# Conformer convolution block with squared-ReLU feed-forward and RMS norms, channels on partitions

A Trainium2 kernel in Tile, and a series of changes to it. Each change is traced through the code, then its result is given.

Channels lie on the 128 partitions and the 512 tokens on the free axis, and every pointwise or feed-forward matmul is three products of high and low halves (`wh`, `wl`, `xh`, `xl`) summed in PSUM. Weight pieces arrive by DMA into four `wr` slots and are split into `wh` and `wl` tiles by ScalarE plus VectorE or GpSimd. Each `pw1` call fills two banks, `glu` gates them, and the 31 depthwise taps are shared out over ScalarE with GpSimd, VectorE and, for the last block, TensorE. Layer norm follows, and the second pointwise matmul and the feed-forward run in groups of four banks, with column sums and scale broadcasts done by small matmuls. TensorE follows code order throughout, the `manual_schedule(engines=ordered)` blocks fix the order on VectorE, ScalarE and GpSimd, and tile slots and data dependences order the rest.

## The reference

~~~python
import jax, jax.numpy as jnp
from jax import lax
import numpy as np
D_MODEL = 2048
BATCH = 1
SEQ = 512
DEPTH = 1
N_MIXERS = 2
GRID_W = 64
N_HEADS = 16
HEAD_DIM = D_MODEL // N_HEADS
WIN_H_MAX = 8
WIN_W = 16
CONV_WIDTH = 31
D_FF = 4 * D_MODEL
N_CONV_LAYERS = (DEPTH + N_MIXERS - 1) // N_MIXERS
N_NA_LAYERS = DEPTH // N_MIXERS
NORM_EPS = 1e-5
kernel_name = "hybrid_conformer_natten_encoder"
def rms_norm(x, g):
    xf = x.astype(jnp.float32)
    y = xf * lax.rsqrt(jnp.mean(xf * xf, axis=-1, keepdims=True) + NORM_EPS)
    return (y * g.astype(jnp.float32)).astype(x.dtype)
def layer_norm(x, g, b):
    xf = x.astype(jnp.float32)
    mu = jnp.mean(xf, axis=-1, keepdims=True)
    xc = xf - mu
    y = xc * lax.rsqrt(jnp.mean(xc * xc, axis=-1, keepdims=True) + NORM_EPS)
    return (y * g.astype(jnp.float32) + b.astype(jnp.float32)).astype(x.dtype)
def conformer_conv(h, w_pw1, b_pw1, w_dw, b_dw, ln_g, ln_b, w_pw2, b_pw2):
    u = h @ w_pw1 + b_pw1
    a, gate = jnp.split(u, 2, axis=-1)
    u = a * jax.nn.sigmoid(gate)
    u = lax.conv_general_dilated(
        u, w_dw[:, None, :], window_strides=(1,),
        padding=[(CONV_WIDTH // 2, CONV_WIDTH // 2)],
        dimension_numbers=("NWC", "WIO", "NWC"),
        feature_group_count=D_MODEL) + b_dw
    u = jax.nn.silu(layer_norm(u, ln_g, ln_b))
    return u @ w_pw2 + b_pw2
def neighbourhood_attention(h, w_qkv, b_qkv, rpb, w_o, b_o):
    bsz, t, _ = h.shape
    rows = t // GRID_W
    kh = min(WIN_H_MAX, rows)
    qkv = (h @ w_qkv + b_qkv).reshape(bsz, rows, GRID_W, 3, N_HEADS, HEAD_DIM)
    q = qkv[:, :, :, 0] * (HEAD_DIM ** -0.5)
    k = qkv[:, :, :, 1]
    v = qkv[:, :, :, 2]
    row_ids = jnp.arange(rows, dtype=jnp.int32)
    row_start = jnp.clip(row_ids - kh // 2, 0, rows - kh)
    col_ids = jnp.arange(GRID_W, dtype=jnp.int32)
    col_start = jnp.clip(col_ids - WIN_W // 2, 0, GRID_W - WIN_W)
    col_idx = col_start[:, None] + jnp.arange(WIN_W, dtype=jnp.int32)[None, :]
    col_bias_idx = col_idx - col_ids[:, None] + (WIN_W - 1)
    rpb_cols = rpb[:, :, col_bias_idx]
    def row_block(r):
        rs = row_start[r]
        q_r = lax.dynamic_index_in_dim(q, r, axis=1, keepdims=False)
        k_band = lax.dynamic_slice_in_dim(k, rs, kh, axis=1)
        v_band = lax.dynamic_slice_in_dim(v, rs, kh, axis=1)
        k_win = k_band[:, :, col_idx]
        v_win = v_band[:, :, col_idx]
        row_bias_idx = rs + jnp.arange(kh, dtype=jnp.int32) - r + (WIN_H_MAX - 1)
        bias = jnp.transpose(rpb_cols[:, row_bias_idx], (0, 2, 1, 3))
        s = jnp.einsum("bqhd,biqjhd->bhqij", q_r, k_win) + bias[None]
        p = jax.nn.softmax(
            s.astype(jnp.float32).reshape(bsz, N_HEADS, GRID_W, kh * WIN_W), axis=-1)
        p = p.reshape(s.shape).astype(v.dtype)
        return jnp.einsum("bhqij,biqjhd->bqhd", p, v_win)
    o = lax.map(row_block, row_ids)
    o = jnp.moveaxis(o, 0, 1).reshape(bsz, t, D_MODEL)
    return o @ w_o + b_o
def sq_relu_mlp(h, w_up, w_down):
    return jnp.square(jax.nn.relu(h @ w_up)) @ w_down
def setup_inputs(seed: int = 0) -> dict:
    key = jax.random.key(seed)
    ks = jax.random.split(key, 24)
    def nrm(k, shape, scale):
        return jax.random.normal(k, shape, jnp.float32) * scale
    d = D_MODEL
    return {
        "x": nrm(ks[0], (BATCH, SEQ, d), 1.0),
        "norm_mix_g": 1.0 + nrm(ks[1], (DEPTH, d), 0.02),
        "norm_ffn_g": 1.0 + nrm(ks[2], (DEPTH, d), 0.02),
        "final_norm_g": 1.0 + nrm(ks[3], (d,), 0.02),
        "conv_w_pw1": nrm(ks[4], (N_CONV_LAYERS, d, 2 * d), d ** -0.5),
        "conv_b_pw1": nrm(ks[5], (N_CONV_LAYERS, 2 * d), 0.02),
        "conv_w_dw": nrm(ks[6], (N_CONV_LAYERS, CONV_WIDTH, d), CONV_WIDTH ** -0.5),
        "conv_b_dw": nrm(ks[7], (N_CONV_LAYERS, d), 0.02),
        "conv_ln_g": 1.0 + nrm(ks[8], (N_CONV_LAYERS, d), 0.02),
        "conv_ln_b": nrm(ks[9], (N_CONV_LAYERS, d), 0.02),
        "conv_w_pw2": nrm(ks[10], (N_CONV_LAYERS, d, d), d ** -0.5),
        "conv_b_pw2": nrm(ks[11], (N_CONV_LAYERS, d), 0.02),
        "na_w_qkv": nrm(ks[12], (N_NA_LAYERS, d, 3 * d), d ** -0.5),
        "na_b_qkv": nrm(ks[13], (N_NA_LAYERS, 3 * d), 0.02),
        "na_rpb": nrm(ks[14], (N_NA_LAYERS, N_HEADS, 2 * WIN_H_MAX - 1, 2 * WIN_W - 1), 0.1),
        "na_w_o": nrm(ks[15], (N_NA_LAYERS, d, d), d ** -0.5),
        "na_b_o": nrm(ks[16], (N_NA_LAYERS, d), 0.02),
        "ffn_w_up": nrm(ks[17], (DEPTH, d, D_FF), d ** -0.5),
        "ffn_w_down": nrm(ks[18], (DEPTH, D_FF, d), D_FF ** -0.5),
    }
def reference(x, norm_mix_g, norm_ffn_g, final_norm_g,
              conv_w_pw1, conv_b_pw1, conv_w_dw, conv_b_dw, conv_ln_g, conv_ln_b,
              conv_w_pw2, conv_b_pw2,
              na_w_qkv, na_b_qkv, na_rpb, na_w_o, na_b_o,
              ffn_w_up, ffn_w_down):
    h = x
    for i in range(DEPTH):
        j = i // N_MIXERS
        hn = rms_norm(h, norm_mix_g[i])
        if i % N_MIXERS == 0:
            h = h + conformer_conv(hn, conv_w_pw1[j], conv_b_pw1[j], conv_w_dw[j],
                                   conv_b_dw[j], conv_ln_g[j], conv_ln_b[j],
                                   conv_w_pw2[j], conv_b_pw2[j])
        else:
            h = h + neighbourhood_attention(hn, na_w_qkv[j], na_b_qkv[j], na_rpb[j],
                                            na_w_o[j], na_b_o[j])
        h = h + sq_relu_mlp(rms_norm(h, norm_ffn_g[i]), ffn_w_up[i], ffn_w_down[i])
    return rms_norm(h, final_norm_g)
_drawn_inputs = setup_inputs
def setup_inputs(seed=0):
    import zlib
    import numpy as np
    out = dict(_drawn_inputs(seed))
    spreads = {}
    factors = {'norm_mix_g': 4.394,
     'norm_ffn_g': 3.32,
     'final_norm_g': 8.683,
     'conv_b_pw1': 4.394,
     'conv_ln_g': 4.199,
     'conv_ln_b': 4.88,
     'conv_b_pw2': 3.203,
     'conv_b_dw': 7.13}
    for name, (base, spread) in spreads.items():
        noise = np.random.default_rng([zlib.crc32(name.encode()), seed]).standard_normal(out[name].shape)
        drawn = base * np.exp(spread * noise) if base else spread * noise
        out[name] = __import__('jax').numpy.asarray(drawn.astype(out[name].dtype))
    for name, factor in factors.items():
        out[name] = (out[name] * factor).astype(out[name].dtype)
    return out
~~~

## The kernel

This version passes the check below.

~~~python
from contextlib import ExitStack
import concourse.bass as bass
import concourse.tile as tile
from concourse import mybir
from concourse.masks import make_identity
from concourse._compat import with_exitstack
F32 = mybir.dt.float32
F32R = mybir.dt.float32r
AF = mybir.ActivationFunctionType
ALU = mybir.AluOpType
PSUM = bass.MemoryType.PSUM
P = 128
T = 512
D = 2048
DFF = 8192
NK = D // P
CW = 31
HALF = CW // 2
UW = T + CW - 1
EPS = 1e-5
C_GMIX, C_GFFN, C_GFIN, C_BA, C_BG, C_BDW, C_LNG, C_LNB, C_BPW2 = (16 * i for i in range(9))
HT = T // 2
EDGE = HT + 16
POOL_TAPS = [5, 6] * 7 + [9]
LAST_POOL, LAST_PE = (8, 9), (7, 8)
PE_TAPS = max(LAST_PE)
PRE = 2
SQ_ENG = "AAPAAPAAPAAPAAPA"
SHIFT_FROM = 4
WARM = 12
X_AT = (1, 2, 4)
PE_AT = (2, 4)
SPLIT_AT = (1, 4)
TAIL = (20, 6, 4, 2, 3)
LN_AT = ((0, 2, 1), (0, 3, 0), (0, 3, 2))
FF_CHUNK = 1024
FIN_POOL = (3, 7)
@with_exitstack
def conformer_layer(ctx: ExitStack, tc: tile.TileContext, xT, vecs, wdw, w1, w2, wup, wdn, outT):
    nc = tc.nc
    const = ctx.enter_context(tc.tile_pool(name="const", bufs=1))
    acts = ctx.enter_context(tc.tile_pool(name="acts", bufs=1))
    wpool = ctx.enter_context(tc.tile_pool(name="wpool", bufs=4))
    pp = ctx.enter_context(tc.tile_pool(name="pp", bufs=1, space=PSUM))
    ctx.enter_context(tc.manual_schedule(engines={mybir.EngineType.PE}))
    vec = const.tile([P, 144], F32, name="vec")
    wd = const.tile([P, NK, CW], F32, name="wd")
    ones = const.tile([P, P], F32, name="ones")
    nc.vector.memset(ones, 1.0)
    ident = const.tile([P, P], F32, name="ident")
    make_identity(nc, ident)
    tiny = const.tile([P, 1], F32, name="tiny")
    nc.scalar.activation(out=tiny, in_=ones[:, 0:1], func=AF.Sigmoid)
    invd = const.tile([P, 2], F32, name="invd")
    nc.vector.memset(invd[:, 0:1], 1.0 / D)
    nc.vector.memset(invd[:, 1:2], -1.0 / D)
    nmean = const.tile([P, P], F32, name="nmean")
    nc.vector.memset(nmean, -1.0 / P)
    mhalf = const.tile([P, 4], F32, name="mhalf")
    nc.vector.memset(mhalf, -0.5)
    def col(base, k):
        return vec[:, base + k : base + k + 1]
    pieces = []
    w1v = w1.rearrange("(k p) (s c) -> p s k c", p=P, s=2)
    for j in range(NK):
        for k in range(0, NK, 4):
            pieces.append((w1v[:, :, k : k + 4, j * P : (j + 1) * P], [P, 2, 4, P]))
    n_p1 = len(pieces)
    def wide(w, r0, c0):
        pieces.append((w[r0 : r0 + 2 * P, c0 : c0 + 512].rearrange("(k p) c -> p k c", p=P), [P, 2, 512]))
    for g in range(4):
        for k in range(0, NK, 2):
            wide(w2, k * P, g * 512)
    for c in range(DFF // FF_CHUNK):
        for g in range(FF_CHUNK // 512):
            for k in range(0, NK, 2):
                wide(wup, k * P, c * FF_CHUNK + g * 512)
        for g in range(4):
            for k in range(0, FF_CHUNK // P, 2):
                wide(wdn, c * FF_CHUNK + k * P, g * 512)
    raws, prepped = {}, {}
    state = {"raw": 0, "prep": 0}
    def fetch(upto):
        while state["raw"] < min(upto, len(pieces)):
            i = state["raw"]
            src, shape = pieces[i]
            r = wpool.tile(shape, F32, tag="wr", name=f"wr{i}")
            if len(shape) == 4:
                for s in range(2):
                    nc.sync.dma_start(out=r[:, s], in_=src[:, s])
            else:
                nc.sync.dma_start(out=r, in_=src)
            raws[i] = r
            state["raw"] += 1
    def split_hi(i):
        shape = pieces[i][1]
        r = raws[i]
        pool, bufs = (ph1, 1) if i == n_p1 else (wpool, 4)
        hi = pool.tile(shape, F32R, tag="wh", name=f"wh{i}", bufs=bufs)
        lo = pool.tile(shape, F32R, tag="wl", name=f"wl{i}", bufs=bufs)
        prepped[i] = (hi, lo)
        nc.scalar.copy(out=hi, in_=r)
    def split_lo(i, eng):
        r = raws.pop(i)
        hi, lo = prepped[i]
        eng.tensor_tensor(out=lo, in0=r, in1=hi.bitcast(F32), op=ALU.subtract)
    def prep(upto):
        fetch(upto + 2)
        while state["prep"] < min(upto, len(pieces)):
            i = state["prep"]
            state["prep"] += 1
            if i:
                split_hi(i)
                split_lo(i, nc.gpsimd if 1 < i < n_p1 else nc.vector)
                continue
            shape = pieces[i][1]
            r = raws.pop(i)
            hi, lo = (wpool.tile(shape, F32R, tag=t, name=f"{t}{i}") for t in ("wh", "wl"))
            for h in range(2):
                nc.scalar.copy(out=hi[:, h], in_=r[:, h])
                nc.vector.tensor_tensor(out=lo[:, h], in0=r[:, h], in1=hi[:, h].bitcast(F32), op=ALU.subtract)
            prepped[i] = (hi, lo)
    def mm3(out, wh, wl, xh, xl, start, stop, **kw):
        nc.tensor.matmul(out, lhsT=wh, rhs=xh, start=start, stop=False, **kw)
        nc.tensor.matmul(out, lhsT=wh, rhs=xl, start=False, stop=False, **kw)
        nc.tensor.matmul(out, lhsT=wl, rhs=xh, start=False, stop=stop, **kw)
    banks_of = {"mm": 4, "x": 3, "y": 1}
    def bank(tag, name):
        return pp.tile([P, T], F32, tag=tag, name=name, bufs=banks_of[tag])
    def diag(r, name, pool):
        n = r.shape[1]
        dg = pool.tile([P, 4, P], F32, tag="diag", name=f"dg_{name}", bufs=2 if pool is ph1 else 1)[:, 0:n]
        nc.vector.tensor_tensor(
            out=dg,
            in0=ident[:, None, :].to_broadcast([P, n, P]),
            in1=r[:, :, None].to_broadcast([P, n, P]),
            op=ALU.mult,
        )
        return dg
    def spread(dg, out, start=True):
        nc.tensor.matmul(
            out, lhsT=ones, rhs=dg.rearrange("p a b -> p (a b)"), start=start, stop=True, skip_group_check=True
        )
        return out
    def colsum(b, c0, parts, t0, n, first, last, neg=0):
        for i, part in enumerate(parts):
            for t in range(n):
                nc.tensor.matmul(
                    b[:, c0 + t : c0 + t + 1],
                    lhsT=part[:, t0 + t * P : t0 + (t + 1) * P],
                    rhs=invd[:, neg : neg + 1],
                    start=first and i == 0 and t == 0,
                    stop=last and i == len(parts) - 1,
                    skip_group_check=True,
                )
    def rms_scale(b, name, pool, n=4):
        ms = pool.tile([P, n], F32, tag=f"ms{n}", name=f"ms_{name}", bufs=2)
        nc.vector.tensor_scalar_add(out=ms, in0=b[:, 0:n], scalar1=EPS)
        r = pool.tile([P, n], F32, tag=f"rr{n}", name=f"rr_{name}", bufs=2)
        nc.gpsimd.tensor_tensor(out=r, in0=ms, in1=mhalf[:, 0:n], op=ALU.pow)
        return diag(r, name, pool)
    p1 = ExitStack()
    ph1 = p1.enter_context(tc.tile_pool(name="ph1", bufs=2, reuse_waits="tile"))
    warm = bank("y", "warm")
    for _ in range(WARM):
        nc.tensor.matmul(warm[:, 0:P], lhsT=ones, rhs=ones, start=True, stop=True)
    xg = [ph1.tile([P, 4, T], F32, tag=f"v{g}", name=f"x{g}", bufs=1) for g in range(4)]
    def load_x(k, n):
        nc.sync.dma_start(
            out=xg[k // 4][:, k % 4 : k % 4 + n, :],
            in_=xT[k * P : (k + n) * P].rearrange("(k p) t -> p k t", p=P),
        )
    nc.scalar.dma_start(out=vec, in_=vecs)
    load_x(0, 1)
    fetch(1)
    load_x(1, 1)
    load_x(2, 2)
    load_x(4, 2)
    fetch(2)
    load_x(6, 2)
    load_x(8, 4)
    fetch(3)
    load_x(12, 4)
    fetch(4)
    nc.sync.dma_start(out=wd, in_=wdw)
    ubuf = [ph1.tile([P, UW], F32, tag=f"u{i}", name=f"u{i}", bufs=1) for i in range(3)]
    for u in ubuf:
        nc.gpsimd.memset(u[:, 0:HALF], 0.0)
        nc.gpsimd.memset(u[:, HALF + T : UW], 0.0)
    def x_of(k):
        return xg[k // 4][:, k % 4, :]
    def split_scaled(pool, tag, name, src, g):
        hi = pool.tile([P, T], F32R, tag=tag[0], name=f"{name}h", bufs=1)
        lo = pool.tile([P, T], F32R, tag=tag[1], name=f"{name}l", bufs=1)
        nc.scalar.activation(out=hi, in_=src, func=AF.Copy, scale=g)
        nc.vector.scalar_tensor_tensor(
            out=lo, in0=src, scalar=g, in1=hi.bitcast(F32), op0=ALU.mult, op1=ALU.subtract
        )
        return hi, lo
    ah, al = [None] * NK, [None] * NK
    ssp = bank("x", "ssx")
    ss = ph1.tile([P, T], F32, tag="S", name="ss", bufs=1)
    for k in range(NK):
        if k % 4 == 2 or k == 0:
            prep(min((k + 2) // 4 + 1, 4))
        ah[k], al[k] = split_scaled(acts, (f"a{2 * k}", f"a{2 * k + 1}"), f"hx{k}", x_of(k), col(C_GMIX, k))
    for k in range(NK):
        sq = ph1.tile([P, T], F32, tag=("sq", "vt", "pc")[k % 3], name=f"sqx{k}")
        eng = SQ_ENG[k]
        if eng == "A":
            nc.scalar.activation(out=sq, in_=x_of(k), func=AF.Square)
        else:
            (nc.gpsimd if eng == "P" else nc.vector).tensor_mul(out=sq, in0=x_of(k), in1=x_of(k))
        if k == 0:
            nc.vector.tensor_copy(out=ssp, in_=sq)
        else:
            nc.vector.tensor_add(out=ss if k == NK - 1 else ssp, in0=sq, in1=ssp)
    def pw1(j, t0=0, n=T, more=False, hooks=None):
        pa, pg = bank("mm", f"pa{j}_{t0}")[:, 0:n], bank("mm", f"pg{j}_{t0}")[:, 0:n]
        for k in range(0, NK, 4):
            i = 4 * j + k // 4
            prep(min(i + 4, n_p1))
            wh, wl = prepped[i] if more else prepped.pop(i)
            for kk in range(4):
                if hooks and k + kk in hooks:
                    hooks[k + kk]()
                xh, xl = ah[k + kk][:, t0 : t0 + n], al[k + kk][:, t0 : t0 + n]
                for s, b in ((0, pa), (1, pg)):
                    mm3(b, wh[:, s, kk], wl[:, s, kk], xh, xl, k + kk == 0, k + kk == NK - 1)
        return pa, pg
    vg = [None] * 4
    box = {}
    def glu(j, pa, pg, t0=0):
        n = pa.shape[1]
        tg = ph1.tile([P, T], F32, tag="tg", name=f"tg{j}_{t0}", bufs=1)[:, 0:n]
        if j < PRE:
            nc.vector.tensor_mul(out=tg, in0=pg, in1=box["rmix"])
            pg = tg
        nc.scalar.activation(out=tg, in_=pg, func=AF.Sigmoid, bias=col(C_BG, j))
        if j < PRE:
            ta = ph1.tile([P, T], F32, tag="ta", name=f"ta{j}", bufs=1)
            nc.vector.tensor_mul(out=ta, in0=pa, in1=box["rmix"])
            pa = ta
        nc.vector.scalar_tensor_tensor(
            out=ubuf[j % 3][:, HALF + t0 : HALF + t0 + n],
            in0=pa,
            scalar=col(C_BA, j),
            in1=tg,
            op0=ALU.add,
            op1=ALU.mult,
        )
    def conv_parts(j, npool, t0=0, n=T, npe=0):
        u = ubuf[j % 3][:, t0 : t0 + n + CW - 1]
        vt = ph1.tile([P, T], F32, tag="vt", name=f"vt{j}_{t0}")[:, 0:n]
        if t0 == 0:
            box["chain"] = [bank("x", f"acc{j}_{i}") for i in range(2)]
        chain = [b[:, t0 : t0 + n] for b in box["chain"]]
        end = CW - npe
        pc = []
        def on_pool(c):
            pm = ph1.tile([P, T], F32, tag="pm", name=f"pm{j}_{t0}_{c}", bufs=3)[:, 0:n]
            if c == 0:
                nc.scalar.activation(
                    out=pm, in_=u[:, 0:n], func=AF.Identity, scale=wd[:, j, 0:1], bias=col(C_BDW, j)
                )
                pc.append(pm)
                return
            nc.scalar.activation(out=pm, in_=u[:, c : c + n], func=AF.Copy, scale=wd[:, j, c : c + 1])
            pn = ph1.tile([P, T], F32, tag="pc", name=f"pc{j}_{t0}_{c}")[:, 0:n]
            nc.gpsimd.tensor_add(out=pn, in0=pc[-1], in1=pm)
            pc.append(pn)
        def on_vector(c):
            acc = chain[(c - npool) % 2]
            src = acc
            if c == npool and j >= SHIFT_FROM:
                src = box["kb"][:, t0 : t0 + n]
            elif c < npool + 2:
                nc.vector.tensor_scalar_mul(out=acc, in0=u[:, c : c + n], scalar1=wd[:, j, c : c + 1])
                return
            nc.vector.scalar_tensor_tensor(
                out=acc if c < end - 1 else vt,
                in0=u[:, c : c + n],
                scalar=wd[:, j, c : c + 1],
                in1=src,
                op0=ALU.mult,
                op1=ALU.add,
            )
        def join():
            nc.vector.tensor_add(out=vt, in0=vt, in1=chain[(end - npool) % 2])
        return on_pool, on_vector, join, vt, pc
    def conv(j, npool):
        on_pool, on_vector, join, vt, pc = conv_parts(j, npool)
        for c in range(npool):
            on_pool(c)
        for c in range(npool, CW):
            on_vector(c)
        join()
        if j % 4 == 0:
            vg[j // 4] = ph1.tile([P, 4, T], F32, tag=f"v{j // 4}", name=f"v{j // 4}", bufs=1)
        nc.gpsimd.tensor_add(out=vg[j // 4][:, j % 4], in0=vt, in1=pc[-1])
    def conv_pe(acce, t0, n, i0, i1, npe):
        u = ubuf[(NK - 1) % 3]
        for i in range(i0, i1):
            c = CW - 1 - i
            nc.tensor.matmul(
                acce[:, t0 : t0 + n],
                lhsT=box["dgw"][:, i],
                rhs=u[:, t0 + c : t0 + c + n],
                start=i == 0,
                stop=i == npe - 1,
                skip_group_check=True,
            )
    def shift():
        box["kb"] = bank("y", "kb")
        nc.tensor.matmul(box["kb"], lhsT=nmean, rhs=vg[0][:, 0, :], start=True, stop=True)
    def sums(j):
        v = vg[j // 4][:, j % 4, :]
        if j < SHIFT_FROM:
            nc.vector.tensor_add(out=v, in0=v, in1=box["kb"])
        sq = ph1.tile([P, T], F32, tag="sq", name=f"sq{j}")
        nc.scalar.activation(out=sq, in_=v, func=AF.Square)
        box[j] = (v, sq)
        if j == NK - 2:
            return
        if j == 0:
            box["S"] = ph1.tile([P, T], F32, tag="S", name="S", bufs=1)
            box["Q"] = ph1.tile([P, T], F32, tag="Q", name="Q", bufs=1)
            nc.gpsimd.tensor_copy(out=box["S"], in_=v)
            nc.gpsimd.tensor_copy(out=box["Q"], in_=sq)
        else:
            nc.gpsimd.tensor_add(out=box["S"], in0=box["S"], in1=v)
            nc.gpsimd.tensor_add(out=box["Q"], in0=box["Q"], in1=sq)
    def x_sum():
        with tc.high_priority():
            b = bank("x", "cs_mix")
            colsum(b, 0, [ss], 0, 4, True, True)
            box["dg"] = rms_scale(b, "mix", ph1)
    def x_scale():
        with tc.high_priority():
            box["rbank"] = spread(box["dg"], bank("x", "sp_mix"))
            box["rmix"] = ph1.tile([P, T], F32, name="rmix", bufs=1)
            nc.scalar.copy(out=box["rmix"], in_=box["rbank"])
    for j in range(NK - 1):
        banks = pw1(j, hooks={X_AT[1]: x_sum, X_AT[2]: x_scale} if j == X_AT[0] else None)
        if j < PRE - 1:
            held = banks
            continue
        if j == PRE - 1:
            xn = ph1.tile([P, 3, T], F32, tag="xn", name="xn", bufs=1)
            for k in range(NK):
                t = xn[:, k % 3, :]
                if k % 2:
                    nc.gpsimd.tensor_mul(out=t, in0=x_of(k), in1=box["rmix"])
                else:
                    nc.vector.tensor_mul(out=t, in0=x_of(k), in1=box["rbank"])
                ah[k], al[k] = split_scaled(acts, (f"a{2 * k}", f"a{2 * k + 1}"), f"hn{k}", t, col(C_GMIX, k))
            if PRE == 2:
                glu(0, *held)
        glu(j, *banks)
        if j == 3:
            shift()
            for i in range(2):
                sums(i)
        if j >= 1:
            conv(j - 1, POOL_TAPS[j - 1])
            if j >= 3:
                sums(j - 1)
        if j == NK - 3:
            box["dgw"] = ph1.tile([P, PE_TAPS, P], F32, tag="xn", name="dgw", bufs=1)
            for i in range(PE_TAPS):
                c = CW - 1 - i
                nc.scalar.activation(out=box["dgw"][:, i], in_=ident, func=AF.Copy, scale=wd[:, NK - 1, c : c + 1])
    last = NK - 1
    halves = (slice(0, HT), slice(HT, T))
    banks_a = pw1(last, 0, EDGE, more=True)
    fetch(n_p1 + 5)
    state["prep"] = n_p1 + 5
    split_hi(n_p1)
    split_lo(n_p1, nc.vector)
    glu(last, *banks_a)
    conv(last - 1, POOL_TAPS[last - 1])
    sums(last - 1)
    banks_b = pw1(last, HT, HT)
    S, Q = box["S"], box["Q"]
    ordered = {mybir.EngineType.DVE, mybir.EngineType.Activation, mybir.EngineType.Pool}
    sqlast = ph1.tile([P, T], F32, tag="sq", name="sqlast")
    vlast = vg[last // 4][:, last % 4]
    mus = ph1.tile([P, T], F32, name="mus", bufs=1)
    sh = [acts.tile([P, T], F32R, tag=f"a{2 * k}", name=f"sh{k}") for k in range(NK)]
    sl = [acts.tile([P, T], F32R, tag=f"a{2 * k + 1}", name=f"sl{k}") for k in range(NK)]
    st = [{}, {}]
    def ln_sums(h):
        t0 = HT * h
        colsum(cols, 4 * h, [S, box[last - 1][0]], t0, 2, h == 0, False, 1)
        colsum(cols, 4 * h + 2, [Q, box[last - 1][1]], t0, 2, False, False)
    def ln_last(h):
        t0 = HT * h
        colsum(cols, 4 * h, [vlast], t0, 2, False, True, 1)
        colsum(cols, 4 * h + 2, [sqlast], t0, 2, False, True)
    def ln_square(h):
        nc.scalar.activation(out=sqlast[:, halves[h]], in_=vlast[:, halves[h]], func=AF.Square)
    def ln_diag_mean(h):
        st[h]["dm"] = diag(cols[:, 4 * h : 4 * h + 2], f"mu{h}", ph1)
    def ln_mean(h):
        b = rstd[:, 0:HT]
        spread(st[h]["dm"], b, h == 1)
        nc.scalar.copy(out=mus[:, halves[h]], in_=b)
    def ln_m2(h):
        st[h]["m2"] = ph1.tile([P, 2], F32, name=f"m2{h}", bufs=1)
        nc.scalar.activation(out=st[h]["m2"], in_=cols[:, 4 * h : 4 * h + 2], func=AF.Square)
    def ln_var(h):
        st[h]["var"] = ph1.tile([P, 2], F32, name=f"var{h}", bufs=1)
        nc.vector.tensor_sub(out=st[h]["var"], in0=cols[:, 4 * h + 2 : 4 * h + 4], in1=st[h]["m2"])
    def ln_guard(h):
        v = st[h]["var"]
        nc.vector.tensor_scalar(out=v, in0=v, scalar1=0.0, scalar2=EPS, op0=ALU.max, op1=ALU.add)
    def ln_power(h):
        st[h]["r"] = ph1.tile([P, 2], F32, name=f"lnr{h}", bufs=1)
        nc.gpsimd.tensor_tensor(out=st[h]["r"], in0=st[h]["var"], in1=mhalf[:, 0:2], op=ALU.pow)
    def ln_diag_scale(h):
        st[h]["dr"] = diag(st[h]["r"], f"lnr{h}", ph1)
    def ln_scale(h):
        spread(st[h]["dr"], scale_of[h], h == 1)
    tmp = {}
    def ln_a(k, h):
        t = ph1.tile([P, T], F32, tag=("pc", "tg")[k % 2], name=f"lt{k}_{h}", bufs=2 - k % 2)[:, 0:HT]
        nc.gpsimd.tensor_add(out=t, in0=vg[k // 4][:, k % 4, halves[h]], in1=mus[:, halves[h]])
        tmp["t", k, h] = t
    def ln_b(k, h):
        t = ph1.tile([P, T], F32, tag=("vt", "ta")[k % 2], name=f"lu{k}_{h}", bufs=2 - k % 2)[:, 0:HT]
        nc.vector.tensor_mul(out=t, in0=tmp["t", k, h], in1=scale_of[h])
        s = ph1.tile([P, HT], F32, tag="ls", name=f"ls{k}_{h}")
        nc.scalar.activation(out=s, in_=t, func=AF.Silu, scale=col(C_LNG, k), bias=col(C_LNB, k))
        nc.scalar.copy(out=sh[k][:, halves[h]], in_=s)
        tmp["s", k, h] = s
    def ln_c(k, h):
        nc.vector.tensor_sub(
            out=sl[k][:, halves[h]], in0=tmp["s", k, h], in1=sh[k][:, halves[h]].bitcast(F32)
        )
    def ln(k):
        t = ph1.tile([P, T], F32, tag="pc", name=f"lt{k}")
        nc.gpsimd.tensor_add(out=t, in0=vg[k // 4][:, k % 4], in1=mus)
        t2 = ph1.tile([P, T], F32, tag="vt", name=f"lu{k}")
        for h in range(2):
            nc.vector.tensor_mul(out=t2[:, halves[h]], in0=t[:, halves[h]], in1=scale_of[h])
        s = ph1.tile([P, T], F32, tag="pm", name=f"ls{k}", bufs=3)
        nc.scalar.activation(out=s, in_=t2, func=AF.Silu, scale=col(C_LNG, k), bias=col(C_LNB, k))
        nc.scalar.copy(out=sh[k], in_=s)
        nc.vector.tensor_sub(out=sl[k], in0=s, in1=sh[k].bitcast(F32))
    with tc.manual_schedule(engines=ordered):
        acc0, rstd = bank("mm", "acce0"), bank("x", "acce1")
        npool, npe = LAST_POOL[0], LAST_PE[0]
        on_pool, on_vector, join, vt, pc = conv_parts(last, npool, 0, HT, npe)
        npool1, npe1 = LAST_POOL[1], LAST_PE[1]
        on_pool1, on_vector1, join1, vt1, pc1 = conv_parts(last, npool1, HT, HT, npe1)
        taps = list(range(npool1, CW - npe1))
        def some(n):
            for _ in range(n):
                if taps:
                    on_vector1(taps.pop(0))
        for c in range(npool):
            on_pool(c)
            if c in SPLIT_AT:
                split_hi(n_p1 + 1 + SPLIT_AT.index(c))
        for c in range(npool, TAIL[0]):
            on_vector(c)
        conv_pe(acc0, 0, HT, 0, npe, npe)
        glu(last, *(b[:, EDGE - HT : HT] for b in banks_b), EDGE)
        some(1)
        cols = bank("y", "cols")
        scale_of = cols[:, HT:T], rstd[:, HT:T]
        ln_sums(0)
        conv_pe(rstd, HT, HT, 0, PE_AT[0], npe1)
        for c in range(TAIL[0], CW - npe - 2):
            on_vector(c)
        v = vlast[:, halves[0]]
        nc.vector.tensor_add(out=v, in0=pc[-1], in1=acc0[:, halves[0]])
        for c in range(CW - npe - 2, CW - npe):
            on_vector(c)
        join()
        nc.vector.tensor_add(out=v, in0=v, in1=vt)
        for c in range(5):
            on_pool1(c)
            if c == 2:
                split_hi(n_p1 + 3)
        ln_square(0)
        for c in range(5, TAIL[1]):
            on_pool1(c)
        some(TAIL[2])
        ln_last(0)
        conv_pe(rstd, HT, HT, PE_AT[0], PE_AT[1], npe1)
        ln_m2(0)
        ln_diag_mean(0)
        ln_var(0)
        ln_guard(0)
        ln_power(0)
        some(3)
        ln_mean(0)
        nc.scalar.activation(out=tiny, in_=ones[:, 0:1], func=AF.Silu)
        ln_sums(1)
        ln_diag_scale(0)
        ln_scale(0)
        conv_pe(rstd, HT, HT, PE_AT[1], npe1, npe1)
        ln_a(0, 0)
        ln_a(1, 0)
        for c in range(TAIL[1], npool1):
            on_pool1(c)
        some(TAIL[3])
        for k in range(0, 8, 2):
            if k < 6:
                ln_a(k + 2, 0)
                ln_a(k + 3, 0)
            ln_b(k, 0)
            ln_b(k + 1, 0)
            if k == 2:
                v = vlast[:, halves[1]]
                nc.vector.tensor_add(out=v, in0=pc1[-1], in1=rstd[:, halves[1]])
                some(99)
                ln_c(k, 0)
                join1()
                nc.vector.tensor_add(out=v, in0=v, in1=vt1)
                ln_square(1)
                ln_c(k + 1, 0)
            else:
                some(TAIL[4])
                ln_c(k, 0)
                ln_c(k + 1, 0)
            if k < 4:
                split_lo(n_p1 + 1 + k // 2, nc.vector)
        split_lo(n_p1 + 3, nc.gpsimd)
        split_hi(n_p1 + 4)
        split_lo(n_p1 + 4, nc.vector)
    def second_sums():
        ln_last(1)
        with tc.manual_schedule(engines=ordered):
            ln_m2(1)
            ln_diag_mean(1)
            ln_var(1)
            ln_guard(1)
            ln_power(1)
            ln_diag_scale(1)
    def second_mean():
        ln_mean(1)
    def second_scale():
        ln_scale(1)
        with tc.manual_schedule(engines=ordered):
            ln_a(0, 1)
            for k in range(8):
                if k < 7:
                    ln_a(k + 1, 1)
                ln_b(k, 1)
                if k:
                    ln_c(k - 1, 1)
            ln_c(7, 1)
        for k in range(8, NK):
            ln(k)
        p1.close()
    ng = {"n": 0}
    pi = {"i": n_p1}
    def group(nk, rows_hi, rows_lo, hooks=None, split=0):
        n = ng["n"]
        ng["n"] += 1
        banks = box["banks"] = [bank("mm" if n % 2 == 0 else "xxxy"[m], f"g{n}_{m}") for m in range(4)]
        i0 = pi["i"]
        pi["i"] += nk // 2
        spans = [(h * HT, HT, p) for h in range(2) for p in range(split)]
        spans += [(0, T, p) for p in range(split, nk // 2)]
        for t0, w, p in spans:
            prep(i0 + p + 3 if t0 or w == T else min(i0 + p + 3, i0 + split))
            wh, wl = prepped[i0 + p]
            tok = slice(t0, t0 + w)
            order = [(kk, m) for kk in range(2) for m in range(4)]
            if w < T:
                order = [(kk, m) for m in range(4) for kk in range(2)]
            for kk, m in order:
                if hooks and kk == 0 and (t0, p, m) in hooks:
                    hooks[t0, p, m]()
                k = 2 * p + kk
                c = slice(m * P, (m + 1) * P)
                mm3(
                    banks[m][:, tok],
                    wh[:, kk, c],
                    wl[:, kk, c],
                    rows_hi[k][:, tok],
                    rows_lo[k][:, tok],
                    k == 0 and t0 == 0,
                    k == nk - 1,
                    skip_group_check=split > 0,
                )
        return banks
    hT = []
    gh, gl = [], []
    Q2 = None
    for g in range(4):
        hooks = {}
        if g == 0:
            hooks = dict(zip(LN_AT, (second_sums, second_mean, second_scale)))
        banks = group(NK, sh, sl, hooks, split=4 if g == 0 else 0)
        if g == 0:
            ph2 = ctx.enter_context(tc.tile_pool(name="ph2", bufs=2, reuse_waits="tile"))
            for i in range(4):
                t = ph2.tile([P, 4, T], F32, tag=f"h{i}", name=f"h{i}", bufs=1)
                nc.sync.dma_start(out=t, in_=xT[i * 4 * P : (i + 1) * 4 * P].rearrange("(k p) t -> p k t", p=P))
                hT.append(t)
            Q2 = ph2.tile([P, T], F32, tag="Q2", name="Q2", bufs=1)
        for m in range(4):
            k = 4 * g + m
            h = hT[g][:, m, :]
            nc.vector.scalar_tensor_tensor(
                out=h, in0=banks[m], scalar=col(C_BPW2, k), in1=h, op0=ALU.add, op1=ALU.add
            )
            if g < 3:
                hi, lo = split_scaled(ph2, (f"b{2 * k}", f"b{2 * k + 1}"), f"g{k}", h, col(C_GFFN, k))
            else:
                hi, lo = split_scaled(acts, (f"a{16 + 2 * m}", f"a{17 + 2 * m}"), f"g{k}", h, col(C_GFFN, k))
            gh.append(hi)
            gl.append(lo)
            sq = ph2.tile([P, T], F32, tag="sq", name=f"sqh{k}")
            nc.scalar.activation(out=sq, in_=h, func=AF.Square)
            if k == 0:
                nc.gpsimd.tensor_copy(out=Q2, in_=sq)
            else:
                nc.gpsimd.tensor_add(out=Q2, in0=Q2, in1=sq)
    r2 = const.tile([P, T], F32, name="r2")
    def ffn_sum():
        b = bank("x", "cs_ffn")
        colsum(b, 0, [Q2], 0, 4, True, True)
        box["dg"] = rms_scale(b, "ffn", ph2)
    def ffn_scale():
        nc.scalar.copy(out=r2, in_=spread(box["dg"], bank("x", "sp_ffn")))
    ffn_hooks = {(0, 3, 0): ffn_sum, (0, 4, 0): ffn_scale}
    n_chunks = DFF // FF_CHUNK
    kc = FF_CHUNK // P
    Q3 = ph2.tile([P, T], F32, tag="Q2", name="Q3", bufs=1)
    for c in range(n_chunks):
        zh, zl = [], []
        for g in range(kc // 4):
            banks = group(NK, gh, gl, ffn_hooks if c == 0 and g == 0 else None)
            for m in range(4):
                k = 4 * g + m
                t = acts.tile([P, T], F32, tag=f"a{24 + k % 3}", name=f"zt{c}_{k}")
                nc.vector.scalar_tensor_tensor(
                    out=t, in0=banks[m], scalar=0.0, in1=r2, op0=ALU.max, op1=ALU.mult
                )
                z = acts.tile([P, T], F32, tag=f"a{27 + k % 3}", name=f"z{c}_{k}")
                nc.scalar.activation(out=z, in_=t, func=AF.Square)
                hi = acts.tile([P, T], F32R, tag=f"a{2 * k}", name=f"zh{c}_{k}")
                lo = acts.tile([P, T], F32R, tag=f"a{2 * k + 1}", name=f"zl{c}_{k}")
                nc.scalar.copy(out=hi, in_=z)
                nc.vector.tensor_sub(out=lo, in0=z, in1=hi.bitcast(F32))
                zh.append(hi)
                zl.append(lo)
        for g in range(4):
            end = c == n_chunks - 1
            if end and g == 3:
                break
            banks = group(kc, zh, zl)
            for m in range(4):
                k = 4 * g + m
                h = hT[g][:, m, :]
                nc.vector.tensor_add(out=h, in0=h, in1=banks[m])
                if end:
                    sq = ph2.tile([P, T], F32, tag=f"b{k}", name=f"sqo{k}", bufs=1)
                    nc.scalar.activation(out=sq, in_=h, func=AF.Square)
                    nc.scalar.activation(out=h, in_=h, func=AF.Copy, scale=col(C_GFIN, k))
                    if k == 0:
                        nc.vector.tensor_copy(out=Q3, in_=sq)
                    else:
                        nc.vector.tensor_add(out=Q3, in0=Q3, in1=sq)
    sqs = [ph2.tile([P, T], F32, tag=f"b{12 + m}", name=f"sqo{12 + m}", bufs=1) for m in range(4)]
    def finish(t0):
        tok = slice(t0, t0 + HT)
        with tc.manual_schedule(engines=ordered):
            for m in range(4):
                h = hT[3][:, m, tok]
                nc.vector.tensor_add(out=h, in0=h, in1=box["banks"][m][:, tok])
                nc.scalar.activation(out=sqs[m][:, tok], in_=h, func=AF.Square)
                if t0 == 0 and m:
                    nc.vector.tensor_add(out=Q3[:, tok], in0=Q3[:, tok], in1=sqs[m - 1][:, tok])
            if t0 == 0:
                nc.vector.tensor_add(out=Q3[:, tok], in0=Q3[:, tok], in1=sqs[3][:, tok])
            for m in range(4):
                h = hT[3][:, m, tok]
                nc.scalar.activation(out=h, in_=h, func=AF.Copy, scale=col(C_GFIN, 12 + m))
    def fin_sum(t0=0):
        b = bank("mm", f"cs_fin{t0}")
        colsum(b, 0, [Q3] if t0 == 0 else [Q3] + sqs, t0, 2, True, True)
        with tc.manual_schedule(engines=ordered):
            box["dg"] = rms_scale(b, f"fin{t0}", ph2, 2)
    def fin_scale(t0=0):
        tok = slice(t0, t0 + HT)
        rf = spread(box["dg"], bank("mm", f"sp_fin{t0}")[:, 0:HT])
        rfs = ph2.tile([P, T], F32, tag="sq", name=f"rfs{t0}")[:, 0:HT]
        with tc.manual_schedule(engines=ordered):
            nc.scalar.copy(out=rfs, in_=rf)
            for i in range(8):
                h2 = hT[i // 2][:, i % 2 * 2 : i % 2 * 2 + 2, tok]
                if i in FIN_POOL:
                    nc.gpsimd.tensor_mul(out=h2, in0=h2, in1=rfs[:, None, :].to_broadcast([P, 2, HT]))
                else:
                    nc.vector.tensor_mul(out=h2, in0=h2, in1=rf[:, None, :].to_broadcast([P, 2, HT]))
        for i in range(8):
            nc.sync.dma_start(
                out=outT[2 * i * P : 2 * (i + 1) * P, tok].rearrange("(k p) t -> p k t", p=P),
                in_=hT[i // 2][:, i % 2 * 2 : i % 2 * 2 + 2, tok],
            )
    group(
        kc,
        zh,
        zl,
        {(HT, 0, 0): lambda: finish(0), (HT, 0, 3): fin_sum, (HT, 1, 2): fin_scale},
        split=kc // 2,
    )
    finish(HT)
    fin_sum(HT)
    fin_scale(HT)
def kernel(**inputs):
    import numpy as np
    import concourse.bacc as bacc
    from concourse.bass_utils import run_bass_kernel_spmd
    a = {k: np.asarray(v) for k, v in inputs.items()}
    def cols(v):
        return v.reshape(-1, P).T
    arrays = {
        "xT": np.ascontiguousarray(a["x"][0].T),
        "vecs": np.ascontiguousarray(
            np.concatenate(
                [
                    cols(a["norm_mix_g"][0]),
                    cols(a["norm_ffn_g"][0]),
                    cols(a["final_norm_g"]),
                    cols(a["conv_b_pw1"][0]),
                    cols(a["conv_b_dw"][0]),
                    cols(a["conv_ln_g"][0]),
                    cols(a["conv_ln_b"][0]),
                    cols(a["conv_b_pw2"][0]),
                ],
                axis=1,
            )
        ),
        "wdw": np.ascontiguousarray(a["conv_w_dw"][0].reshape(CW, NK, P).transpose(2, 1, 0)),
        "w1": np.ascontiguousarray(a["conv_w_pw1"][0]),
        "w2": np.ascontiguousarray(a["conv_w_pw2"][0]),
        "wup": np.ascontiguousarray(a["ffn_w_up"][0]),
        "wdn": np.ascontiguousarray(a["ffn_w_down"][0]),
    }
    nc = bacc.Bacc("TRN2", target_bir_lowering=False, num_devices=1)
    args = [
        nc.dram_tensor(n, v.shape, mybir.dt.from_np(v.dtype), kind="ExternalInput").ap() for n, v in arrays.items()
    ]
    out = nc.dram_tensor("outT", (D, T), F32, kind="ExternalOutput").ap()
    with tile.TileContext(nc, schedule_with_timeline_sim=True) as tc:
        conformer_layer(tc, *args, out)
    r = run_bass_kernel_spmd(nc, [arrays], core_ids=[0])
    return np.ascontiguousarray(r.results[0]["outT"].T)[None]
~~~

## The check

Each version is built for the chip and then run in the instruction-level simulator with its race detector on. The run must end, and the outputs must be finite and agree with the reference within bounds. A version can fail by a data race (a PSUM bank conflict among them), a semaphore race, a deadlock, NaN or inf, wrong values, a read of memory that it has not written, or a refusal by the build. The simulator fills memory that was never written with NaN and refuses most reads of bytes that still belong to an earlier tile. Tile gives a tile its slot at its first write; tiles of one tag take their slots in the order in which the code first writes them, while other ready work may be reordered; a deadlock over slots is found when the kernel is built.

## Change 1, to the kernel above

~~~diff
--- before.py
+++ after.py
@@ -225,6 +225,13 @@
                 if hooks and k + kk in hooks:
                     hooks[k + kk]()
                 xh, xl = ah[k + kk][:, t0 : t0 + n], al[k + kk][:, t0 : t0 + n]
+                if j == 0:
+                    for w, x, stop in ((wh, xh, False), (wh, xl, False), (wl, xh, k + kk == NK - 1)):
+                        for s, b in ((0, pa), (1, pg)):
+                            nc.tensor.matmul(
+                                b, lhsT=w[:, s, kk], rhs=x, start=k + kk == 0 and x is xh and w is wh, stop=stop
+                            )
+                    continue
                 for s, b in ((0, pa), (1, pg)):
                     mm3(b, wh[:, s, kk], wl[:, s, kk], xh, xl, k + kk == 0, k + kk == NK - 1)
         return pa, pg
~~~

For `j == 0`, `pw1` now issues the three split products of each `kk` alternately into `pa` and `pg` instead of calling `mm3` once per bank. Two things are to be checked: whether `start` is true for exactly the first matmul into each of `pa` and `pg`, and whether each bank still receives all three products of every `k + kk` before its `stop`.

`xh` and `xl` are bound once per `kk`, and `wh` and `wl` once per piece, so the `is` tests compare the very objects that the tuple holds. At `k + kk == 0` the entry `(wh, xh, False)` makes `start` true for `s` 0 into `pa` and for `s` 1 into `pg`. The second entry fails `x is xh`, the third fails `w is wh`, and for `k + kk` from 1 to 15 the first comparison is false. `pa` and `pg` are separate `mm` tiles of 512 fp32, one 2 KiB bank each. The Trainium skill's page on PSUM says that a clearing matmul clears bits only in its own bank, so opening `pg` leaves the partial sum in `pa` alone.

Every `kk` sends each bank three products: `wh` with `xh`, `wh` with `xl`, `wl` with `xh`. Sixteen values give 48 per bank. `stop` is true only in the third entry at `k + kk` 15, the last product into either bank, and `continue` keeps `mm3` from adding anything twice.

Verdict: it passes the check.

Result: the version passed the check.

## Change 2, on top of change 1

~~~diff
--- before.py
+++ after.py
@@ -27,7 +27,8 @@
 PRE = 2
 SQ_ENG = "AAPAAPAAPAAPAAPA"
 SHIFT_FROM = 4
-WARM = 12
+WARM = 8
+SQ_LAG, ADD_FROM, FIRST_POOL = 2, 5, 6
 X_AT = (1, 2, 4)
 PE_AT = (2, 4)
 SPLIT_AT = (1, 4)
@@ -109,17 +110,8 @@
         while state["prep"] < min(upto, len(pieces)):
             i = state["prep"]
             state["prep"] += 1
-            if i:
-                split_hi(i)
-                split_lo(i, nc.gpsimd if 1 < i < n_p1 else nc.vector)
-                continue
-            shape = pieces[i][1]
-            r = raws.pop(i)
-            hi, lo = (wpool.tile(shape, F32R, tag=t, name=f"{t}{i}") for t in ("wh", "wl"))
-            for h in range(2):
-                nc.scalar.copy(out=hi[:, h], in_=r[:, h])
-                nc.vector.tensor_tensor(out=lo[:, h], in0=r[:, h], in1=hi[:, h].bitcast(F32), op=ALU.subtract)
-            prepped[i] = (hi, lo)
+            split_hi(i)
+            split_lo(i, nc.gpsimd if FIRST_POOL <= i < n_p1 else nc.vector)
     def mm3(out, wh, wl, xh, xl, start, stop, **kw):
         nc.tensor.matmul(out, lhsT=wh, rhs=xh, start=start, stop=False, **kw)
         nc.tensor.matmul(out, lhsT=wh, rhs=xl, start=False, stop=False, **kw)
@@ -165,23 +157,24 @@
     for _ in range(WARM):
         nc.tensor.matmul(warm[:, 0:P], lhsT=ones, rhs=ones, start=True, stop=True)
     xg = [ph1.tile([P, 4, T], F32, tag=f"v{g}", name=f"x{g}", bufs=1) for g in range(4)]
-    def load_x(k, n):
+    def load_x(k, n=1):
         nc.sync.dma_start(
             out=xg[k // 4][:, k % 4 : k % 4 + n, :],
             in_=xT[k * P : (k + n) * P].rearrange("(k p) t -> p k t", p=P),
         )
     nc.scalar.dma_start(out=vec, in_=vecs)
-    load_x(0, 1)
-    fetch(1)
-    load_x(1, 1)
-    load_x(2, 2)
-    load_x(4, 2)
-    fetch(2)
-    load_x(6, 2)
-    load_x(8, 4)
-    fetch(3)
-    load_x(12, 4)
-    fetch(4)
+    for i in range(4):
+        raws[i] = wpool.tile(pieces[i][1], F32, tag="wr", name=f"wr{i}")
+        prepped[i] = tuple(wpool.tile(pieces[i][1], F32R, tag=t, name=f"{t}{i}") for t in ("wh", "wl"))
+    state["raw"] = state["prep"] = 4
+    for k in range(NK):
+        if k == 0:
+            load_x(k)
+        nc.sync.dma_start(out=raws[k // 4][:, :, k % 4], in_=pieces[k // 4][0][:, :, k % 4])
+        if k and k < 4:
+            load_x(k)
+        elif k and k % 2 == 0:
+            load_x(k, 2)
     nc.sync.dma_start(out=wd, in_=wdw)
     ubuf = [ph1.tile([P, UW], F32, tag=f"u{i}", name=f"u{i}", bufs=1) for i in range(3)]
     for u in ubuf:
@@ -200,21 +193,46 @@
     ah, al = [None] * NK, [None] * NK
     ssp = bank("x", "ssx")
     ss = ph1.tile([P, T], F32, tag="S", name="ss", bufs=1)
-    for k in range(NK):
-        if k % 4 == 2 or k == 0:
-            prep(min((k + 2) // 4 + 1, 4))
-        ah[k], al[k] = split_scaled(acts, (f"a{2 * k}", f"a{2 * k + 1}"), f"hx{k}", x_of(k), col(C_GMIX, k))
-    for k in range(NK):
-        sq = ph1.tile([P, T], F32, tag=("sq", "vt", "pc")[k % 3], name=f"sqx{k}")
-        eng = SQ_ENG[k]
-        if eng == "A":
-            nc.scalar.activation(out=sq, in_=x_of(k), func=AF.Square)
+    sqx = {}
+    def square_x(k):
+        sqx[k] = ph1.tile([P, T], F32, tag=("sq", "vt", "pc")[k % 3], name=f"sqx{k}")
+        if SQ_ENG[k] == "A":
+            nc.scalar.activation(out=sqx[k], in_=x_of(k), func=AF.Square)
         else:
-            (nc.gpsimd if eng == "P" else nc.vector).tensor_mul(out=sq, in0=x_of(k), in1=x_of(k))
+            nc.gpsimd.tensor_mul(out=sqx[k], in0=x_of(k), in1=x_of(k))
+    def add_x(k):
         if k == 0:
-            nc.vector.tensor_copy(out=ssp, in_=sq)
+            nc.vector.tensor_copy(out=ssp, in_=sqx[k])
         else:
-            nc.vector.tensor_add(out=ss if k == NK - 1 else ssp, in0=sq, in1=ssp)
+            nc.vector.tensor_add(out=ss if k == NK - 1 else ssp, in0=sqx[k], in1=ssp)
+    ordered = {mybir.EngineType.DVE, mybir.EngineType.Activation, mybir.EngineType.Pool}
+    with tc.manual_schedule(engines=ordered):
+        todo, added = list(range(NK)), 0
+        for k in range(NK):
+            ah[k], al[k] = split_scaled(acts, (f"a{2 * k}", f"a{2 * k + 1}"), f"hx{k}", x_of(k), col(C_GMIX, k))
+            i, kk = divmod(k, 4)
+            if i == 0 or kk % 2 == 0:
+                part = slice(kk, kk + 1 + (i > 0))
+                r, (hi, lo) = raws[i][:, :, part], prepped[i]
+                nc.scalar.copy(out=hi[:, :, part], in_=r)
+                nc.vector.tensor_tensor(
+                    out=lo[:, :, part], in0=r, in1=hi[:, :, part].bitcast(F32), op=ALU.subtract
+                )
+            if k >= SQ_LAG:
+                square_x(k - SQ_LAG)
+            if k >= ADD_FROM and (k - ADD_FROM) % 2 == 0:
+                add_x(added)
+                added += 1
+        for k in range(NK - SQ_LAG, NK):
+            while added < k - 3:
+                add_x(added)
+                added += 1
+            square_x(k)
+        while added < NK:
+            add_x(added)
+            added += 1
+    for i in range(4):
+        raws.pop(i)
     def pw1(j, t0=0, n=T, more=False, hooks=None):
         pa, pg = bank("mm", f"pa{j}_{t0}")[:, 0:n], bank("mm", f"pg{j}_{t0}")[:, 0:n]
         for k in range(0, NK, 4):
@@ -389,7 +407,6 @@
     sums(last - 1)
     banks_b = pw1(last, HT, HT)
     S, Q = box["S"], box["Q"]
-    ordered = {mybir.EngineType.DVE, mybir.EngineType.Activation, mybir.EngineType.Pool}
     sqlast = ph1.tile([P, T], F32, tag="sq", name="sqlast")
     vlast = vg[last // 4][:, last % 4]
     mus = ph1.tile([P, T], F32, name="mus", bufs=1)
~~~

The opening weight splits, squares and sums are interleaved per `k` inside a `manual_schedule` block, with the first four weight pieces loaded by slices before it. Two things are to be checked: whether the DMA and `part` slices fill all of `raws[i]` and `prepped[i]`, and whether the fixed engine order lets each `square_x` get its slot from an earlier tile that `add_x` has released.

Sixteen DMAs write `raws[k // 4][:, :, k % 4]`, four per tile, so all four planes of each raw tile are filled. For `i` 0 `part` is one plane at each of four `kk`; for `i` 1 to 3 it is `slice(0, 2)` and `slice(2, 4)`. Each `prepped[i]` is covered.

Squares rotate over `sq`, `vt` and `pc`, two slots each, so `square_x(m)` needs `add_x(m - 6)`. The loop issues `square_x(m)` at `k` = m + 2 and `add_x(m)` at `k` = 5 + 2m. Squares 6, 7 and 8 find their adds in earlier turns, and square 9 waits on `add_x(3)` of its own turn, whose ScalarE inputs all stand ahead of square 9.

At `k` 12 `square_x(10)`, on ScalarE, needs a `vt` slot; squares 4 and 7 hold both. `add_x(4)` is issued at `k` 13, on VectorE behind the `scalar_tensor_tensor` of `split_scaled` for 13. That reads `hi` of 13, whose ScalarE `activation` stands behind `square_x(10)`. Square waits for add, add for subtraction, subtraction for copy, copy for square.

Verdict: it deadlocks.

Result: the version deadlocked.

~~~text
DeadlockException: Deadlock detected!
Tile sqx11_256 (needed by I-257, InstTensorTensor from kernel.py::202) is waiting for a slot of tag 'pc' of pool 'ph1' (bufs=2); all of that tag's slots are held by sqx5_211, sqx8_235.
Tile sqx10_250 (needed by I-251, InstActivation from kernel.py::200) is waiting for a slot of tag 'vt' of pool 'ph1' (bufs=2); all of that tag's slots are held by sqx4_205, sqx7_226.
Tile wh7_419 (needed by I-421, InstTensorCopy from kernel.py::103) is waiting for a slot of tag 'wh' of pool 'wpool' (bufs=4); all of that tag's slots are held by wh3_114, wh4_324, wh5_355, wh6_386.
Tile wr10_458 (needed by I-459, InstDMACopy from kernel.py::91) is waiting for a slot of tag 'wr' of pool 'wpool' (bufs=4); all of that tag's slots are held by wr3_113, wr7_352, wr8_383, wr9_416.
[cut]
~~~

## Change 3, on top of change 1

~~~diff
--- before.py
+++ after.py
@@ -27,7 +27,8 @@
 PRE = 2
 SQ_ENG = "AAPAAPAAPAAPAAPA"
 SHIFT_FROM = 4
-WARM = 12
+WARM = 8
+SQ_LAG, ADD_FROM, FIRST_POOL = 2, 5, 6
 X_AT = (1, 2, 4)
 PE_AT = (2, 4)
 SPLIT_AT = (1, 4)
@@ -109,17 +110,8 @@
         while state["prep"] < min(upto, len(pieces)):
             i = state["prep"]
             state["prep"] += 1
-            if i:
-                split_hi(i)
-                split_lo(i, nc.gpsimd if 1 < i < n_p1 else nc.vector)
-                continue
-            shape = pieces[i][1]
-            r = raws.pop(i)
-            hi, lo = (wpool.tile(shape, F32R, tag=t, name=f"{t}{i}") for t in ("wh", "wl"))
-            for h in range(2):
-                nc.scalar.copy(out=hi[:, h], in_=r[:, h])
-                nc.vector.tensor_tensor(out=lo[:, h], in0=r[:, h], in1=hi[:, h].bitcast(F32), op=ALU.subtract)
-            prepped[i] = (hi, lo)
+            split_hi(i)
+            split_lo(i, nc.gpsimd if FIRST_POOL <= i < n_p1 else nc.vector)
     def mm3(out, wh, wl, xh, xl, start, stop, **kw):
         nc.tensor.matmul(out, lhsT=wh, rhs=xh, start=start, stop=False, **kw)
         nc.tensor.matmul(out, lhsT=wh, rhs=xl, start=False, stop=False, **kw)
@@ -165,23 +157,24 @@
     for _ in range(WARM):
         nc.tensor.matmul(warm[:, 0:P], lhsT=ones, rhs=ones, start=True, stop=True)
     xg = [ph1.tile([P, 4, T], F32, tag=f"v{g}", name=f"x{g}", bufs=1) for g in range(4)]
-    def load_x(k, n):
+    def load_x(k, n=1):
         nc.sync.dma_start(
             out=xg[k // 4][:, k % 4 : k % 4 + n, :],
             in_=xT[k * P : (k + n) * P].rearrange("(k p) t -> p k t", p=P),
         )
     nc.scalar.dma_start(out=vec, in_=vecs)
-    load_x(0, 1)
-    fetch(1)
-    load_x(1, 1)
-    load_x(2, 2)
-    load_x(4, 2)
-    fetch(2)
-    load_x(6, 2)
-    load_x(8, 4)
-    fetch(3)
-    load_x(12, 4)
-    fetch(4)
+    for i in range(4):
+        raws[i] = wpool.tile(pieces[i][1], F32, tag="wr", name=f"wr{i}")
+        prepped[i] = tuple(wpool.tile(pieces[i][1], F32R, tag=t, name=f"{t}{i}") for t in ("wh", "wl"))
+    state["raw"] = state["prep"] = 4
+    for k in range(NK):
+        if k == 0:
+            load_x(k)
+        nc.sync.dma_start(out=raws[k // 4][:, :, k % 4], in_=pieces[k // 4][0][:, :, k % 4])
+        if k and k < 4:
+            load_x(k)
+        elif k and k % 2 == 0:
+            load_x(k, 2)
     nc.sync.dma_start(out=wd, in_=wdw)
     ubuf = [ph1.tile([P, UW], F32, tag=f"u{i}", name=f"u{i}", bufs=1) for i in range(3)]
     for u in ubuf:
@@ -200,21 +193,43 @@
     ah, al = [None] * NK, [None] * NK
     ssp = bank("x", "ssx")
     ss = ph1.tile([P, T], F32, tag="S", name="ss", bufs=1)
-    for k in range(NK):
-        if k % 4 == 2 or k == 0:
-            prep(min((k + 2) // 4 + 1, 4))
-        ah[k], al[k] = split_scaled(acts, (f"a{2 * k}", f"a{2 * k + 1}"), f"hx{k}", x_of(k), col(C_GMIX, k))
-    for k in range(NK):
-        sq = ph1.tile([P, T], F32, tag=("sq", "vt", "pc")[k % 3], name=f"sqx{k}")
-        eng = SQ_ENG[k]
-        if eng == "A":
-            nc.scalar.activation(out=sq, in_=x_of(k), func=AF.Square)
+    sqx = {}
+    def square_x(k):
+        sqx[k] = ph1.tile([P, T], F32, tag=("sq", "vt", "pc")[k % 3], name=f"sqx{k}")
+        if SQ_ENG[k] == "A":
+            nc.scalar.activation(out=sqx[k], in_=x_of(k), func=AF.Square)
         else:
-            (nc.gpsimd if eng == "P" else nc.vector).tensor_mul(out=sq, in0=x_of(k), in1=x_of(k))
+            nc.gpsimd.tensor_mul(out=sqx[k], in0=x_of(k), in1=x_of(k))
+    def add_x(k):
         if k == 0:
-            nc.vector.tensor_copy(out=ssp, in_=sq)
+            nc.vector.tensor_copy(out=ssp, in_=sqx[k])
         else:
-            nc.vector.tensor_add(out=ss if k == NK - 1 else ssp, in0=sq, in1=ssp)
+            nc.vector.tensor_add(out=ss if k == NK - 1 else ssp, in0=sqx[k], in1=ssp)
+    ordered = {mybir.EngineType.DVE, mybir.EngineType.Activation, mybir.EngineType.Pool}
+    with tc.manual_schedule(engines=ordered):
+        added = 0
+        for k in range(NK):
+            ah[k], al[k] = split_scaled(acts, (f"a{2 * k}", f"a{2 * k + 1}"), f"hx{k}", x_of(k), col(C_GMIX, k))
+            i, kk = divmod(k, 4)
+            if i == 0 or kk % 2 == 0:
+                part = slice(kk, kk + 1 + (i > 0))
+                r, (hi, lo) = raws[i][:, :, part], prepped[i]
+                nc.scalar.copy(out=hi[:, :, part], in_=r)
+                nc.vector.tensor_tensor(
+                    out=lo[:, :, part], in0=r, in1=hi[:, :, part].bitcast(F32), op=ALU.subtract
+                )
+            if k >= SQ_LAG and len(sqx) < added + 6:
+                square_x(len(sqx))
+            if k >= ADD_FROM and (k - ADD_FROM) % 2 == 0:
+                add_x(added)
+                added += 1
+        while added < NK:
+            while len(sqx) < min(added + 6, NK):
+                square_x(len(sqx))
+            add_x(added)
+            added += 1
+    for i in range(4):
+        raws.pop(i)
     def pw1(j, t0=0, n=T, more=False, hooks=None):
         pa, pg = bank("mm", f"pa{j}_{t0}")[:, 0:n], bank("mm", f"pg{j}_{t0}")[:, 0:n]
         for k in range(0, NK, 4):
@@ -389,7 +404,6 @@
     sums(last - 1)
     banks_b = pw1(last, HT, HT)
     S, Q = box["S"], box["Q"]
-    ordered = {mybir.EngineType.DVE, mybir.EngineType.Activation, mybir.EngineType.Pool}
     sqlast = ph1.tile([P, T], F32, tag="sq", name="sqlast")
     vlast = vg[last // 4][:, last % 4]
     mus = ph1.tile([P, T], F32, name="mus", bufs=1)
~~~

The opening phase is interleaved per `k` under `manual_schedule`, with sliced weight loads and `square_x` issued only while `len(sqx) < added + 6`. Two things are to be checked: whether each `square_x` tile's slot in `sq`, `vt` or `pc` is freed by an `add_x` that the fixed order can reach first, and whether the `part` slices write all of `prepped[i]` before `pw1` reads it.

Squares rotate over `sq`, `vt` and `pc` with two slots each, so `square_x(n)` takes the slot of square n - 6, which `add_x(n - 6)` releases. The test `len(sqx) < added + 6` lets square n be issued only when n - 6 < `added`, that is, when that add already stands earlier in the code. In the loop squares 6, 7, 8, 9 and 10 come at `k` 8, 9, 10, 12 and 14, while adds 0 to 4 come at `k` 5, 7, 9, 11 and 13. The closing `while` issues squares 11 to 15 under the same bound. Every slot wait and every data read points back in code order, so the fixed orders of the three engines close no circle.

For `i` 0 `part` covers planes 0, 1, 2 and 3 in four turns. For `i` 1 to 3 it is `slice(0, 2)` at `kk` 0 and `slice(2, 4)` at `kk` 2. Each `hi` slice is copied by ScalarE and each `lo` slice subtracted by VectorE, from planes filled by sixteen DMAs. The matmuls of `pw1` come later in the code and depend on those writes.

Verdict: it passes the check.

Result: the version passed the check.

## Change 4, to the kernel above

~~~diff
--- before.py
+++ after.py
@@ -420,16 +420,16 @@
     def ln_diag_scale(h):
         st[h]["dr"] = diag(st[h]["r"], f"lnr{h}", ph1)
     def ln_scale(h):
-        spread(st[h]["dr"], scale_of[h], h == 1)
+        spread(st[h]["dr"], rstd[:, halves[h]])
     tmp = {}
     def ln_a(k, h):
-        t = ph1.tile([P, T], F32, tag=("pc", "tg")[k % 2], name=f"lt{k}_{h}", bufs=2 - k % 2)[:, 0:HT]
+        t = ph1.tile([P, T], F32, tag=("pc", "tg")[k % 2], name=f"lt{k}_{h}")[:, 0:HT]
         nc.gpsimd.tensor_add(out=t, in0=vg[k // 4][:, k % 4, halves[h]], in1=mus[:, halves[h]])
         tmp["t", k, h] = t
     def ln_b(k, h):
-        t = ph1.tile([P, T], F32, tag=("vt", "ta")[k % 2], name=f"lu{k}_{h}", bufs=2 - k % 2)[:, 0:HT]
-        nc.vector.tensor_mul(out=t, in0=tmp["t", k, h], in1=scale_of[h])
-        s = ph1.tile([P, HT], F32, tag="ls", name=f"ls{k}_{h}")
+        t = ph1.tile([P, T], F32, tag=("vt", "ta")[k % 2], name=f"lu{k}_{h}")[:, 0:HT]
+        nc.vector.tensor_mul(out=t, in0=tmp["t", k, h], in1=rstd[:, halves[h]])
+        s = ph1.tile([P, T], F32, tag="pm", name=f"ls{k}_{h}", bufs=3)[:, 0:HT]
         nc.scalar.activation(out=s, in_=t, func=AF.Silu, scale=col(C_LNG, k), bias=col(C_LNB, k))
         nc.scalar.copy(out=sh[k][:, halves[h]], in_=s)
         tmp["s", k, h] = s
~~~

`ln_scale` now spreads into `rstd[:, halves[h]]` with `start` true, `ln_b` reads it there, and several temporaries change tag or `bufs`. Two things are to be checked: whether the partial `conv_pe` sum in `rstd[:, HT:T]` keeps accumulating across `ln_scale(0)`, and whether every column that `ln` reads through `scale_of` has been written with the scale of its half.

`spread` has `start=True` as its default, so `ln_scale(0)` opens a group in `rstd[:, 0:HT]`. `rstd` is one 2 KiB bank, and `conv_pe` has put taps `i` 0 to 3 into `rstd[:, HT:T]`. By the Trainium skill's PSUM page that start clears the bits of the whole bank, so the next `conv_pe`, from `i` 4, overwrites those taps. At the second place both `ln_scale` calls now write `rstd`, while `ln` still reads `scale_of[0]`, which is `cols[:, HT:T]`. The first would give wrong values and the second would read columns that nothing has written in that tile; neither is reached in a run.

A third is met earlier, while tiles are being declared. `glu` declares tag `tg` of `ph1` with `bufs=1`. `ln_a` passes no `bufs`, so an odd `k` asks the same tag for the pool's default of 2. Tiles of one tag share one set of slots, which cannot have two sizes. `ln_a(0, 0)` uses `pc`, where 2 agrees; `ln_a(1, 0)` asks for `tg` and contradicts `glu`. Construction stops at that call, before any matmul executes.

Verdict: the build refuses it.

Result: the version was refused by the build.

~~~text
AssertionError: In a pool, same tags must have the same bufs, align_bytes and offset, but bufs 2 != 1 or align_bytes 32 != 32 or offset None != None for tg
  line 753, in kernel: conformer_layer(tc, *args, out)
  line 505, in conformer_layer: ln_a(1, 0)
  line 426, in ln_a: t = ph1.tile([P, T], F32, tag=("pc", "tg")[k % 2], name=f"lt{k}_{h}")[:, 0:HT]
~~~
